# A change to a kernel

A Trainium2 kernel in raw Bass. Each change is traced through the code before it is run; then its result is given, and at the end why.

## The inputs

From the reference program:

~~~python
D_MODEL = 2048
BATCH = 1
SEQ = 256
DEPTH = 1
N_HEADS = 16
QK_NOPE_DIM = 128
QK_ROPE_DIM = 64
QK_HEAD_DIM = QK_NOPE_DIM + QK_ROPE_DIM
V_HEAD_DIM = 128
Q_LORA_RANK = 512
KV_LORA_RANK = 512
ROPE_THETA = 10000.0
Q_BLOCK = 128
POOL_WINDOWS = (2, 4, 8, 16)
POOL_GROUPS = 4
POOL_GROUP_DIM = D_MODEL // 8
POOL_WIDTH = POOL_GROUPS * POOL_GROUP_DIM
N_BRANCHES = 2
D_FF = (8 * D_MODEL + 3 * 256 - 1) // (3 * 256) * 256
EPS = 1e-6
IN_SPLITS = (Q_LORA_RANK, KV_LORA_RANK, QK_ROPE_DIM, POOL_WIDTH, N_BRANCHES * D_MODEL)
D_IN = sum(IN_SPLITS)
CHUNK = 64
SB_HEADS = 8
SB_HEAD_DIM = 128
SB_WIDTH = SB_HEADS * SB_HEAD_DIM
SGU_GROUPS = 8
SGU_GROUP_DIM = 128
SGU_WIDTH = SGU_GROUPS * SGU_GROUP_DIM
SGU_LEN = 128
D_FF_2 = 4 * D_MODEL
IN_COLS = 3 * SB_WIDTH + 2 * SGU_WIDTH + 2 * D_MODEL
_drawn_inputs = setup_inputs
def setup_inputs(seed=0):
    out = dict(first_inputs(seed))
    for name, value in second_inputs(seed + 1).items():
        if name != "x":
            out[name + "_2"] = value
    return out
def setup_inputs(seed=0):
    import zlib
    import numpy as np
    out = dict(_drawn_inputs(seed))
    spreads = {}
    factors = {'attn_norm_g': 4.413,
     'b_gate': 8.0,
     'q_a_norm_g': 8.0,
     'kv_a_norm_g': 8.0,
     'q_norm_g': 8.0,
     'k_norm_g': 8.0,
     'pool_scale': 14.532,
     'ffn_norm_g': 12.816,
     'g_q_2': 200.0,
     'g_k_2': 200.0,
     'sgu_ln_g_2': 38.384,
     'sgu_ln_b_2': 200.0,
     'b_spatial_2': 31.616,
     'g_mix_2': 5.24,
     'g_ff_2': 8.0}
    for name, (base, spread) in spreads.items():
        noise = np.random.default_rng([zlib.crc32(name.encode()), seed]).standard_normal(out[name].shape)
        drawn = base * np.exp(spread * noise) if base else spread * noise
        out[name] = __import__('jax').numpy.asarray(drawn.astype(out[name].dtype))
    for name, factor in factors.items():
        out[name] = (out[name] * factor).astype(out[name].dtype)
    return out
~~~

## The kernel

This version passes the check below. Parts that the changes do not touch are left out, as marked.

~~~python
import numpy as np
import concourse.bass as bass
from concourse import mybir
F32 = mybir.dt.float32
F32R = mybir.dt.float32r
I32 = mybir.dt.int32
ALU = mybir.AluOpType
ACT = mybir.ActivationFunctionType
AX = mybir.AxisListType
P = 128
TOK = 2
S = TOK * P
D = 2048
KC = D // P
N = 512
# ... lines 16 to 39 left out
SPLIT = 4
# ... lines 41 to 56 left out
PLAN = [
# ... lines 58 to 64 left out
    ("ffn_first", 1, [FULL, FULL]),
# ... lines 66 to 71 left out
    ("out2", 1, [FULL] * 4),
    ("ffn2_first", 1, [FULL]),
# ... lines 74 to 76 left out
class At:
    def __init__(self, name, i=0):
        gran = panel = 0
        for stage, turns, panels in PLAN:
            sizes = [k // 2 for k, _ in panels]
            if stage == name:
                break
            gran += turns * sum(sizes)
            panel += turns * len(panels)
        self.i, self.panels = i, panels
        self.gran0, self.panel0 = gran, panel
        self.starts = [sum(sizes[:p]) for p in range(len(sizes) + 1)]
        self.per = self.starts[-1]
        assert turns == 1 or self.per % (2 * RAW) == 0
    def gran(self, p, k=0):
        return self.i * self.per + (self.gran0 + self.starts[p] + k)
    def slot(self, p, k=0):
        return (self.gran0 + self.starts[p] + k) % SPLIT
    def raw_slot(self, p, k=0):
        return (self.gran0 + self.starts[p] + k) // 2 % RAW
    def loads(self, p, k=0):
        return self.i * (16 * self.per // (2 * RAW)) + 16 * ((self.gran0 + self.starts[p] + k) // (2 * RAW) + 1)
    def end(self, p):
        return self.gran(p, self.panels[p][0] // 2)
    def panel(self, p):
        return self.i * len(self.panels) + (self.panel0 + p)
    def pair(self, p):
        return (self.panel0 + p) % 2
def two_blocks(nc, x, positions, attn_norm_g, w_in, b_gate, q_a_norm_g, w_q_b, kv_a_norm_g, w_kv_b,
# ... lines 106 to 117 left out
    lhs_hi = place("lhs_hi", [P, KC, S], F32R)
    lhs_lo = place("lhs_lo", [P, KC, S], F32R)
    raw = place("raw", [P, RAW, 4, N])
    w_hi = place("w_hi", [P, SPLIT, 2, N], F32R)
    w_lo = place("w_lo", [P, SPLIT, 2, N], F32R)
    mix = place("mix", [P, TOK, 2 * D])
# ... lines 124 to 138 left out
    def part(start, *shape):
        size = int(np.prod(shape))
        ap = arena[:, start:start + size]
        if len(shape) == 2:
            return ap.rearrange("p (a b) -> p a b", a=shape[0])
        if len(shape) == 3:
            return ap.rearrange("p (a b c) -> p a b c", a=shape[0], b=shape[1])
        return ap
    gain = part(0, D)
    pool_a = part(2048, 4, 384)
    gain_cq = part(3584, N)
    gain_ckv = part(4096, N)
    junk = part(4608, N)
    q_rows = part(0, TOK, 2, QK)
    k_rows = part(768, TOK, 2, QK)
    v_rows = part(1536, TOK, 2, VDIM)
    q_tn = part(2048, 2, S)
    k_tn = part(2560, 2, S)
    p_t = part(2048, 2, 384)
    q_tr = part(3072, 2, S)
    k_tr = part(3584, 2, S)
    gate_tmp = part(3072, TOK, N)
    probs = part(4096, 2, 384)
    squares = part(4096, TOK, 2, QK)
    rope_a = part(4096, TOK, 2, ROPE)
    rope_b = part(4352, TOK, 2, ROPE)
    gain_q = part(5120, QK)
    gain_k = part(5312, QK)
    bias = part(5504, N)
    act_f = part(2048, TOK, N)
# ... lines 169 to 174 stand in the diff
    z_neg = part(0, 384)
    z_pos = part(384, 384)
    z_abs = part(768, 384)
    att = part(1152, 384)
    k_head = part(1536, S)
    v_head = part(1792, TOK, P)
    gain_qk = mix[:, 0, D:2 * D]
    qk_rows = mix[:, 1, D:D + 1024].rearrange("p (a b) -> p a b", a=TOK)
    qk_sq = mix[:, 1, D + 1024:2 * D].rearrange("p (a b) -> p a b", a=TOK)
    ln_g, ln_b = mix[:, 0, 0:SGU], mix[:, 0, SGU:2 * SGU]
    ws_raw = mix[:, 1, 0:1024].rearrange("p (g j) -> p g j", g=GROUPS)
    ws_t = mix[:, 1, 1024:2048].rearrange("p (g i) -> p g i", g=GROUPS)
    w_grp = act_t[:, 8:16, :].rearrange("p (g c) d -> p g c d", g=4)
    gain_rows = act_t[0:KC, 0, 0:P]
    cq_rows = mix[:, :, D:D + N]
    ckv_rows = mix[:, :, D + N:D + 2 * N]
    u_rows = mix[:, :, D + 2 * N:2 * D]
    ident = con[:, C_ID:C_ID + P]
    causal = con[:, C_CAUSAL:C_CAUSAL + 384]
    after = con[:, C_AFTER:C_AFTER + P]
# ... lines 195 to 209 left out
    sem = nc.alloc_semaphore
# ... lines 211 to 213 left out
    gran_used = sem("gran_used")
# ... lines 215 to 229 left out
    turned = sem("turned")
    lhs_hi_ready = sem("lhs_hi_ready")
    lhs_ready = sem("lhs_ready")
# ... lines 233 to 240 left out
    mix_ones = sem("mix_ones")
    kr_sq = sem("kr_sq")
    gate_in = sem("gate_in")
    gate_out = sem("gate_out")
    q_sq = sem("q_sq")
    kv_sq = sem("kv_sq")
    qk_done = sem("qk_done")
    qk_turned = sem("qk_turned")
    qk_copied = sem("qk_copied")
    scored = sem("scored")
    max_ready = sem("max_ready")
    exp_done = sem("exp_done")
    p_ready = sem("p_ready")
    p_turned = sem("p_turned")
    p_copied = sem("p_copied")
    av_done = sem("av_done")
# ... lines 257 to 262 stand in the diff
    hid_hi_ready = sem("hid_hi_ready")
    hid_lo_ready = sem("hid_lo_ready")
    qk2_sq = sem("qk2_sq")
    qk2_ready = sem("qk2_ready")
    qk2_turned = sem("qk2_turned")
    qk2_copied = sem("qk2_copied")
    gelu_done = sem("gelu_done")
    ln_done = sem("ln_done")
    ws_turned = sem("ws_turned")
    ws_ready = sem("ws_ready")
    sgu_mm = sem("sgu_mm")
    sgu_rows = sem("sgu_rows")
    sgu_turned = sem("sgu_turned")
    keys_copied = sem("keys_copied")
    values_copied = sem("values_copied")
    z_done = sem("z_done")
# ... lines 279 to 286 left out
    def hid_rows(low, c0):
        return low[:, c0:c0 + 4, :].rearrange("p c (t a i) -> p (c t) a i", t=TOK, a=4)
# ... lines 289 to 291 left out
    with block:
        @block.sync
        def _(sp):
            def load(at, p, w, col, row0=0, groups=None):
                kch, n = at.panels[p]
                for g in range(kch // 4) if groups is None else groups:
                    k = 2 * g
                    sp.wait_ge(lo_ready, at.gran(p, k) + 2)
# ... lines 300 to 306 left out
            for b in range(4):
# ... lines 308 to 312 left out
                load(at, 0, w1, COL_POOL, groups=[b])
            for p, col in enumerate((COL_POOL + N, COL_KR, 0, COL_KV)):
                load(at, p + 1, w1, col)
            with sp.Fori(0, 2) as i:
# ... lines 317 to 323 left out
            with sp.Fori(0, (PAIRS - 2) // 2) as i:
# ... lines 325 to 336 left out
            at = At("ffn_first")
# ... lines 338 to 344 left out
            with sp.Fori(0, NB1 - 2) as i:
# ... lines 346 to 352 left out
            with sp.Fori(0, 2) as i:
# ... lines 354 to 359 left out
            with sp.Fori(0, 4) as i:
                load(At("mix2", i), 0, w_ob_2[0], i * N)
                load(At("mix2", i), 1, w_oa_2[0], i * N)
            for p in range(4):
                load(At("out2"), p, w_out_2[0], p * N)
            load(At("ffn2_first"), 0, w_ff1_2[0], 0)
# ... lines 366 to 369 left out
            with sp.Fori(0, NB2 - 2) as i:
# ... lines 371 to 381 left out
        def _(pool):
# ... lines 383 to 394 left out
            to_all(gain_ckv, kv_a_norm_g[0], "cq")
            pool.dma_start(pool_a, pool_mats).then_inc(loaded["pool"], 16)
            pool.dma_start(w_grp, w_pool_grp[0].rearrange("g (c p) d -> p g c d", p=P)
                           ).then_inc(loaded["pool"], 16)
            pool.wait_ge(low_turned, 4)
            nc.gpsimd.memset(mix[:, :, D:2 * D], 1.0).then_inc(mix_ones, 1)
            to_all(bias, b_gate[0, 0:N], "bias")
            with pool.Fori(1, PAIRS) as u:
                pool.wait_ge(bias_used, u)
                to_all(bias, b_gate[0, bass.ds(u * N, N)], "bias")
            def move_hid(b, first=False):
                pool.wait_ge(hid_flipped, b + 1)
                if not first:
                    pool.wait_ge(hid_lo_ready, b)
                pool.sem_inc(hid_moving, 1)
                for f in range(4):
# ... lines 411 to 418 stand in the diff
            pool.wait_ge(side_go, 2)
            to_all(gain, g_mix_2[0], "gain")
            to_all(gain_qk[:, 0:SB], g_q_2[0].rearrange("h d -> (h d)"), "qk2")
            to_all(gain_qk[:, SB:2 * SB], g_k_2[0].rearrange("h d -> (h d)"), "qk2")
            pool.wait_ge(side_go, 3)
            to_all(ln_g, sgu_ln_g_2[0], "ln")
            to_all(ln_b, sgu_ln_b_2[0], "ln")
# ... lines 426 to 431 stand in the diff
        def _(act):
            def hi(at, p, k0, k1, after_panel=None):
                for k in range(k0, k1):
                    width = at.panels[p][1] if after_panel is None else after_panel
                    act.wait_ge(raw_loaded[at.raw_slot(p, k)], at.loads(p, k))
                    act.wait_ge(gran_used, at.gran(p, k) + 1)
                    h = (at.gran0 + at.starts[p] + k) % 2
                    nc.scalar.activation(w_hi[:, at.slot(p, k), :, 0:width],
                                         raw[:, at.raw_slot(p, k), 2 * h:2 * h + 2, 0:width],
                                         ACT.Copy).then_inc(hi_ready, 1)
            def panel_done(at, p):
                act.wait_ge(gran_used, at.end(p) + SPLIT)
            def root(n_before, dst, src):
                act.wait_ge(ms_ready, n_before + 1)
                nc.scalar.activation(dst, src, ACT.Sqrt).then_inc(rms_ready, 1)
            def squares_of(b, at=None, p=None):
                if at is not None:
                    act.wait_ge(evac_done, at.panel(p) + 1 + EVAC_CREDIT)
                for t in range(TOK):
                    nc.scalar.activation(mix[:, 1, 2 * D - N:2 * D], xres[:, t, b * N:(b + 1) * N],
                                         ACT.Square, accum_out=x_ss[:, t, b:b + 1])
                    act.drain()
                if b == 3:
                    act.sem_inc(sumsq, 1)
# ... lines 456 to 462 stand in the diff
                nc.scalar.activation(lhs_hi[:, 4 * kq:4 * kq + 4, t * P:(t + 1) * P],
                                     aux[:, p % 4, :].rearrange("p (c t) -> p c t", c=4),
                                     ACT.Copy).then_inc(lhs_hi_ready, 1)
            def pieces(r, kq, free=None):
                piece(r, 2 * kq, free)
                piece(r, 2 * kq + 1, free)
            def scaled_pieces(kq):
                for p in (2 * kq, 2 * kq + 1):
                    t = p % 2
                    act.wait_ge(scaled, p + 1)
# ... lines 473 to 486 stand in the diff
                pieces(r, 3, at.gran(p, 8) + SPLIT)
                hi(nxt, 0, 6, 8)
            act.sem_inc(gran_used, SPLIT)
            at = At("in")
            for b in range(4):
                scaled_pieces(b)
                hi(at, 0, 2 * b, 2 * b + 2)
                if b:
                    act.wait_ge(x_loaded[b - 1], 16)
                    squares_of(b - 1)
            act.wait_ge(x_loaded[3], 16)
            squares_of(3)
            hi(at, 1, 0, 2)
            x_norm(0)
            hi(at, 1, 2, 8)
            act.wait_ge(angles, 1)
# ... lines 503 to 513 left out
            for p in range(2, 5):
# ... lines 515 to 526 left out
                if p == 4:
                    for b in range(4):
                        act.wait_ge(pool_mm, b + 1)
                        nc.scalar.activation(act_t[:, 2 * b:2 * b + 2, :],
                                             aux[:, b, :].rearrange("p (c t) -> p c t", c=2), ACT.Copy)
                    act.drain().then_inc(pool_out, 1)
            nxt = At("pool")
            hi(nxt, 0, 0, 4)
            for j in range(8):
                act.wait_ge(pool_mm, 4 + j // 2 + 1)
                act.wait_ge(loaded["cols"], 32)
                nc.scalar.activation(low_hi[:, j, :], aux[:, j // 2, (j % 2) * S:(j % 2 + 1) * S], ACT.Copy,
# ... lines 539 to 541 left out
            with act.Fori(0, 2) as i:
# ... lines 543 to 545 left out
            def turned_low():
                for q in range(4):
                    act.wait_ge(low_turned, q + 1)
                    c0, t = 4 * (q // 2), q % 2
                    nc.scalar.activation(low_hi[:, c0:c0 + 4, t * P:(t + 1) * P],
                                         aux[:, q, :].rearrange("p (c t) -> p c t", c=4),
                                         ACT.Copy).then_inc(low_hi_ready, 1)
            def attend_a(u):
                root(u + 2, inv, inv)
            def attend_b(u):
                act.wait_ge(qk_turned, u)
                nc.scalar.activation(q_tn, aux[:, 0, :].rearrange("p (h t) -> p h t", h=2), ACT.Copy)
                nc.scalar.activation(k_tn, aux[:, 1, :].rearrange("p (h t) -> p h t", h=2), ACT.Copy)
                nc.scalar.activation(q_tr[0:ROPE], aux[0:ROPE, 2, :].rearrange("p (h t) -> p h t", h=2),
                                     ACT.Copy)
                nc.scalar.activation(k_tr[0:ROPE], aux[0:ROPE, 3, :].rearrange("p (h t) -> p h t", h=2),
                                     ACT.Copy)
# ... lines 563 to 572 left out
            def attend_d(u):
                act.wait_ge(p_turned, u)
                nc.scalar.activation(p_t, aux[:, 2:4, 0:384], ACT.Copy).then_inc(p_copied, 1)
            def attend_e(u):
                act.wait_ge(av_done, u)
                nc.scalar.activation(act_t[:, bass.ds(u * 2 - 2, 2), :],
                                     aux[:, 0, :].rearrange("p (h t) -> p h t", h=2), ACT.Copy
# ... lines 580 to 584 left out
            def rows_kv(at, p, u):
# ... lines 586 to 589 left out
                nc.scalar.activation(v_rows, kv[:, :, :, NOPE:NOPE + VDIM], ACT.Copy)
# ... lines 591 to 621 left out
            with act.Fori(0, (PAIRS - 2) // 2) as i:
# ... lines 623 to 639 left out
            bridge(1, at, 5, At("out"))
            at, nxt = At("out"), At("ffn_first")
# ... lines 642 to 646 left out
            bridge(2, at, 3, nxt, lambda: squares_of(2, at, 2))
            squares_of(3, at, 3)
            def hid_turn(b, c0=0):
                act.wait_ge(hid_moved, b * 256 + 256)
                nc.scalar.activation(hid_rows(low_hi, c0), hid_t.rearrange("p a n i -> p n a i"),
                                     ACT.Copy).then_inc(hid_hi_ready, 1)
# ... lines 653 to 659 left out
            at = At("ffn_first")
# ... lines 661 to 678 left out
            with act.Fori(0, NB1 - 2) as i:
                block(At("ffn", i), i)
            at, nxt = At("ffn_last"), At("in2")
# ... lines 682 to 684 left out
            pieces(3, 0)
            hi(at, 6, 8, 10)
            squares_of(1, at, 7)
            pieces(3, 1)
            hi(at, 6, 10, 12)
            squares_of(2, at, 8)
            pieces(3, 2)
            hi(nxt, 0, 4, 6)
            squares_of(3, at, 9)
            pieces(3, 3)
            hi(nxt, 0, 6, 8)
            at = At("in2")
            def values2(at, p):
                panel_done(at, p)
                for t in range(TOK):
                    nc.scalar.activation(vb[:, t, (p - 8) * N:(p - 7) * N], pairs[at.pair(p)][:, t, :],
                                         ACT.Copy, scale=x_inv[:, t:t + 1])
                act.drain().then_inc(gelu_done, 1)
            def next_key(head):
                nc.scalar.activation(k_head, qk_t[:, bass.ds(head + 8, 1), :].rearrange("p a t -> p (a t)"),
                                     ACT.Copy)
# ... lines 706 to 709 left out
            for p in range(1, 10):
                panel_done(at, p - 1)
                src = pairs[at.pair(p - 1)]
                if p <= 4:
# ... lines 714 to 721 left out
                    for t in range(TOK):
                        act.wait_ge(qk2_turned, 2 * p + t - 1)
                        nc.scalar.activation(qk_t[:, 4 * p - 4:4 * p, t * P:(t + 1) * P],
                                             aux[:, t, :].rearrange("p (c t) -> p c t", c=4),
                                             ACT.Copy).then_inc(qk2_copied, 1)
                    hi(at, p, 10, 12)
                elif p <= 8:
# ... lines 729 to 733 left out
                    if p == 6:
                        act.wait_ge(ws_turned, 1)
                        for b in range(2):
                            nc.scalar.activation(ws_t[:, 4 * b:4 * b + 4, :],
                                                 aux[:, b, :].rearrange("p (g i) -> p g i", g=4), ACT.Copy)
# ... lines 739 to 741 left out
                else:
                    values2(at, 8)
                    hi(at, 9, 4, 6)
                    for b in range(4):
                        act.wait_ge(sgu_turned, b + 1)
                        nc.scalar.activation(act_t[:, 2 * b:2 * b + 2, :],
                                             aux[:, b, :].rearrange("p (c t) -> p c t", c=2), ACT.Copy)
# ... lines 749 to 751 left out
            def head2(at, p, head, last=False):
# ... lines 753 to 758 left out
                nc.scalar.activation(v_head, vb[:, :, bass.ds(head * P, P)], ACT.Copy)
# ... lines 760 to 766 left out
                if last:
                    for kq in range(3):
                        act.wait_ge(gran_used, at.gran(p, 2 * kq + 2) + SPLIT)
# ... lines 770 to 775 left out
                for t in range(TOK):
                    nc.scalar.activation(mix[:, t, bass.ds(head * N, N)], pairs[at.pair(p)][:, t, :],
# ... lines 778 to 780 left out
                nc.scalar.activation(act_t[:, bass.ds(head + 8, 1), :].rearrange("p a t -> p (a t)"),
                                     aux[:, 2, 0:S], ACT.Copy)
                act.drain().then_inc(av_stored, 1)
            with act.Fori(0, SB_HEADS // 2 - 1) as i:
# ... lines 785 to 790 left out
            with act.Fori(1, 3) as i:
                hi(At("mix2", i), 0, 4, 12)
            bridge(4, At("mix2", 3), 0, At("out2"))
            at, nxt = At("out2"), At("ffn2_first")
# ... lines 795 to 799 left out
            bridge(5, at, 3, nxt, lambda: squares_of(2, at, 2))
            squares_of(3, at, 3)
            at = At("ffn2_first")
# ... lines 803 to 817 left out
            with act.Fori(0, NB2 - 2) as i:
# ... lines 819 to 823 left out
        def _(dve):
            v = nc.vector
            def lo(at, p, k0, k1, width=None):
                for k in range(k0, k1):
                    n = at.panels[p][1] if width is None else width
                    h = (at.gran0 + at.starts[p] + k) % 2
                    dve.wait_ge(hi_ready, at.gran(p, k) + 1)
                    v.tensor_tensor(w_lo[:, at.slot(p, k), :, 0:n],
                                    raw[:, at.raw_slot(p, k), 2 * h:2 * h + 2, 0:n],
                                    w_hi[:, at.slot(p, k), :, 0:n].bitcast(F32),
                                    ALU.subtract).then_inc(lo_ready, 1)
            def panel_done(at, p):
                dve.wait_ge(gran_used, at.end(p) + SPLIT)
            def inverse_root(n_roots, dst, src, count, between=None):
                v.tensor_scalar(dst, src, 1.0 / count, EPS, ALU.mult, ALU.add).then_inc(ms_ready, 1)
                if between is not None:
                    between()
# ... lines 841 to 848 left out
                dve.sem_inc(x_inv_ready, 1)
            def gained(b):
                c = slice(b * N, (b + 1) * N)
                v.tensor_tensor(mix[:, :, c], xres[:, :, c],
                                gain[:, c].unsqueeze(1).broadcast_to([P, TOK, N]), ALU.mult
                                ).then_inc(rows_ready, 2)
            def pieces(n_hi, kq):
                for p in (2 * kq, 2 * kq + 1):
                    dst = slice(p % 2 * P, (p % 2 + 1) * P)
                    dve.wait_ge(lhs_hi_ready, n_hi + p + 1)
                    v.tensor_tensor(lhs_lo[:, 4 * kq:4 * kq + 4, dst],
                                    aux[:, p % 4, :].rearrange("p (c t) -> p c t", c=4),
                                    lhs_hi[:, 4 * kq:4 * kq + 4, dst].bitcast(F32),
                                    ALU.subtract).then_inc(lhs_ready, 1)
            def refill(n_hi, kq):
                dve.wait_ge(lhs_hi_ready, n_hi + kq + 1)
# ... lines 865 to 880 stand in the diff
                lo(nxt, 0, 6, 8)
            def rope(dst, src, tmp_a, tmp_b, heads):
                def table(t):
                    return t if heads is None else t.unsqueeze(2).broadcast_to([P, TOK, heads, ROPE])
                def halves(ap):
                    if heads is None:
                        return ap[:, :, 0:HALF], ap[:, :, HALF:ROPE]
                    return ap[:, :, :, 0:HALF], ap[:, :, :, HALF:ROPE]
                c, s = table(cosd[:]), table(sind[:])
                v.tensor_tensor(tmp_a, src, c, ALU.mult)
                v.tensor_tensor(halves(tmp_b)[0], halves(src)[1], halves(s)[0], ALU.mult)
                v.tensor_tensor(halves(tmp_b)[1], halves(src)[0], halves(s)[1], ALU.mult)
                dve.drain()
                v.tensor_tensor(dst, tmp_a, tmp_b, ALU.add)
                dve.drain()
            def rope_angles():
# ... lines 897 to 931 left out
            for b in range(4):
                for p in (2 * b, 2 * b + 1):
                    dve.wait_ge(turned, p + 1)
                    v.tensor_tensor(mix[:, p % 2, b * N:(b + 1) * N].rearrange("p (c t) -> p c t", c=4),
# ... lines 936 to 938 left out
                for p in (2 * b, 2 * b + 1):
                    t = p % 2
                    dve.wait_ge(lhs_hi_ready, p + 1)
                    v.tensor_tensor(lhs_lo[:, 4 * b:4 * b + 4, t * P:(t + 1) * P],
                                    mix[:, t, b * N:(b + 1) * N].rearrange("p (c t) -> p c t", c=4),
                                    lhs_hi[:, 4 * b:4 * b + 4, t * P:(t + 1) * P].bitcast(F32),
                                    ALU.subtract).then_inc(lhs_ready, 1)
# ... lines 946 to 986 left out
            nxt = At("pool")
            lo(nxt, 0, 0, 4)
            for j in range(8):
                dve.wait_ge(low_hi_ready, j // 2 * 2 + 2)
                v.scalar_tensor_tensor(low_lo[:, j, :], aux[:, j // 2, (j % 2) * S:(j % 2 + 1) * S],
                                       cols[:, j:j + 1], low_hi[:, j, :].bitcast(F32),
                                       ALU.mult, ALU.subtract).then_inc(low_ready, 1)
# ... lines 994 to 996 left out
            with dve.Fori(0, 2) as i:
                at = At("pool", i)
                for p in range(2):
                    lo(at, p, 4, 8)
                    panel_done(at, p)
                    v.tensor_copy(mix[:, :, bass.ds(i * (2 * N) + p * N, N)], pairs[at.pair(p)][:]
                                  ).then_inc(evac_done, 1)
            def turned_low():
                for q in range(4):
                    dve.wait_ge(low_hi_ready, 8 + q + 1)
                    c0, t = 4 * (q // 2), q % 2
                    v.tensor_tensor(low_lo[:, c0:c0 + 4, t * P:(t + 1) * P],
                                    aux[:, q, :].rearrange("p (c t) -> p c t", c=4),
                                    low_hi[:, c0:c0 + 4, t * P:(t + 1) * P].bitcast(F32),
                                    ALU.subtract).then_inc(low_ready, 1)
# ... lines 1012 to 1047 left out
            def sub(at, p, u, has_last, last=False):
# ... lines 1049 to 1078 left out
                m = mix[:, :, bass.ds(u * N, N)]
# ... lines 1080 to 1094 left out
            with dve.Fori(0, (PAIRS - 2) // 2) as i:
# ... lines 1096 to 1098 left out
            def add_branch(pair, col):
                a = mix[:, :, bass.ds(col + D, N)]
                m = mix[:, :, bass.ds(col, N)]
# ... lines 1102 to 1104 left out
                dve.drain().then_inc(rows_ready, 2)
            def add_x(at, p, col, pair=None):
                panel_done(at, p)
                xs = xres[:, :, col:col + N]
                ps = pairs[at.pair(p) if pair is None else pair][:]
                v.tensor_tensor(xs, xs, ps, ALU.add)
                dve.drain().then_inc(evac_done, 1)
            at = At("attn_o")
            attend_a(PAIRS)
            attend_b(PAIRS)
            lo(at, 0, 4, 10)
            attend_c(PAIRS)
            lo(at, 0, 10, 14)
            dve.sem_inc(evac_done, 2)
            dve.wait_ge(av_stored, PAIRS)
            refill(8, 3)
            dve.sem_inc(side_go, 1)
# ... lines 1122 to 1151 stand in the diff
                                hid_rows(low_hi, c0).bitcast(F32), ALU.subtract).then_inc(hid_lo_ready, 1)
            def flip_hid(b):
                if b is not None:
                    dve.wait_ge(hid_moved, b * 256)
                v.transpose(hid_x.rearrange("p f n i -> p n f i"),
                            hid.rearrange("p t (c d) -> p c t d", c=4)).then_inc(hid_flipped, 1)
            def silu_gate(at, p, b):
                dve.wait_ge(act_ready, b + 1)
                for t in range(TOK):
                    v.scalar_tensor_tensor(hid[:, t, :], pairs[at.pair(p)][:, t, :], x_inv[:, t:t + 1],
                                           act_f[:, t, :], ALU.mult, ALU.mult)
                dve.drain().then_inc(evac_done, 1)
            def times_up(at, p, b):
                panel_done(at, p)
                for t in range(TOK):
                    v.scalar_tensor_tensor(hid[:, t, :], pairs[at.pair(p)][:, t, :], x_inv[:, t:t + 1],
# ... lines 1168 to 1173 left out
            at = At("ffn_first")
# ... lines 1175 to 1194 left out
            with dve.Fori(0, NB1 - 2) as i:
                block(At("ffn", i), i)
            at, nxt = At("ffn_last"), At("in2")
            block(at, NB1 - 2, True)
            dve.wait_ge(loaded["gain"], 32)
            for j in range(4):
# ... lines 1201 to 1203 left out
                if j:
                    pieces(28, j - 1)
            lo(nxt, 0, 4, 6)
            pieces(28, 3)
            lo(nxt, 0, 6, 8)
# ... lines 1209 to 1252 left out
            for t in range(TOK):
                v.tensor_scalar(vs[:, t, :], vs[:, t, :], ln_mv[:, 2 * t:2 * t + 1], ln_inv[:, t:t + 1],
                                ALU.subtract, ALU.mult)
# ... lines 1256 to 1280 left out
            def head2(at, p, head, last=False):
# ... lines 1282 to 1288 left out
                v.tensor_tensor(z_neg, z_neg, z_abs, ALU.subtract)
# ... lines 1290 to 1295 left out
                v.tensor_tensor(z_neg, z_neg, aux[:, 1, 0:384], ALU.subtract).then_inc(log_a, 1)
# ... lines 1297 to 1309 left out
            with dve.Fori(0, SB_HEADS // 2 - 1) as i:
                for p in range(2):
                    head2(At("gates2", i), p, i * 2 + p)
            for p in range(2):
                head2(At("gates2_last"), p, SB_HEADS - 2 + p, p == 1)
            at = At("mix2")
            dve.wait_ge(av_stored, 2 * PAIRS)
            def mix_turn(at, i):
                m = mix[:, :, bass.ds(i * N, N)]
                panel_done(at, 0)
                v.tensor_tensor(m, m, pairs[at.pair(0)][:], ALU.mult)
                dve.drain().then_inc(evac_done, 1)
            dve.sem_inc(side_go, 1)
            refill(36, 3)
            lo(at, 0, 4, 8)
            mix_turn(at, 0)
# ... lines 1326 to 1344 stand in the diff
                for t in range(TOK):
                    v.scalar_tensor_tensor(hid[:, t, :], src[:, t, :], x_inv[:, t:t + 1], act_f[:, t, :],
                                           ALU.mult, ALU.mult)
                dve.drain().then_inc(evac_done, 1)
                dve.sem_inc(hid_ready, 1)
                flip_hid(b)
            lo(at, 0, 8, 12)
            x_norm(5, 18)
            relu_square(at, NB1, pairs[at.pair(0)][:])
            def block2(at, i, last=False):
                lo(at, 0, 4, 8)
                lo(at, 1, 0, 2)
                hid_turn(i + NB1)
                lo(at, 1, 2, 4)
                relu_square(at, i + (NB1 + 1), third)
                for j in range(4):
# ... lines 1361 to 1364 left out
            with dve.Fori(0, NB2 - 2) as i:
# ... lines 1366 to 1373 left out
        def _(pe):
            def group(at, p, g, left, c0, ps, start, stop):
                kch, n = at.panels[p]
                hi_t, lo_t = left
                for h in range(2):
                    k = 2 * g + h
                    pe.wait_ge(lo_ready, at.gran(p, k) + 1 + LO_CREDIT)
# ... lines 1381 to 1391 left out
                    mm.then_inc(gran_used, 1)
            def bank_free(at, p):
                pe.wait_ge(evac_done, at.panel(p) - 1 + EVAC_CREDIT)
            def gemm(at, p, left, c0=0, groups=None, ps=None, start=True, stop=True):
                ps = pairs[at.pair(p)] if ps is None else ps
                kch = at.panels[p][0]
                groups = range(kch // 4) if groups is None else groups
                if groups[0] == 0:
                    bank_free(at, p)
                for g in groups:
                    group(at, p, g, left, c0, ps, start, stop)
            wide, low = (lhs_hi, lhs_lo), (low_hi, low_lo)
            def turn(dst, src):
                return nc.tensor.transpose(dst, src, ident[0:src.shape[0], :])
            def pieces(r, f, kq):
                pe.wait_ge(rows_ready, 8 * r + 2 * kq + 2)
                for p in (2 * kq, 2 * kq + 1):
                    if p >= 4:
                        pe.wait_ge(lhs_ready, 8 * f + p - 3)
                    for c in range(4):
                        ins = turn(aux[:, p % 4, c * P:(c + 1) * P],
                                   mix[:, p % 2, (4 * kq + c) * P:(4 * kq + c + 1) * P])
                    ins.then_inc(turned, 1)
            def gemm_after(at, f, left, c0=0, r=None, ps=None):
                for g in range(4):
                    pe.wait_ge(lhs_ready, 8 * f + 2 * g + 2)
# ... lines 1418 to 1428 stand in the diff
                    if p == 3:
                        pe.wait_ge(gain_t_ready, 1)
                    if p >= 4:
                        pe.wait_ge(scaled, p - 3)
                    for c in range(4):
                        ins = turn(aux[:, p % 4, c * P:(c + 1) * P],
                                   xres[:, p % 2, (4 * kq + c) * P:(4 * kq + c + 1) * P])
                    ins.then_inc(turned, 1)
            pe.wait_ge(ident_loaded, 16)
            pe.wait_ge(loaded["gain_rows"], 16)
            nc.tensor.transpose(aux[:, 3, 0:KC], gain_rows, ident[0:KC, 0:KC]).then_inc(gain_turned, 1)
            at = At("in")
            x_pieces(0)
            for g in range(4):
                if g < 3:
                    x_pieces(g + 1)
                pe.wait_ge(lhs_ready, 2 * g + 2)
                gemm(at, 0, wide, groups=[g])
            for p in range(1, 4):
                gemm(at, p, wide)
# ... lines 1449 to 1458 left out
            gemm(at, 4, wide)
# ... lines 1460 to 1468 left out
            with pe.Fori(0, 2) as i:
                for p in range(2):
                    for g in range(2):
                        pe.wait_ge(low_ready, 4 * g + 4)
                        gemm(At("pool", i), p, low, groups=[g])
# ... lines 1474 to 1515 left out
            def sub(at, p, u, has_last):
                gemm(at, p, wide, groups=[0, 1])
# ... lines 1518 to 1521 left out
                gemm(at, p, wide, groups=[2])
                if has_last:
                    score(u)
                gemm(at, p, wide, groups=[3])
# ... lines 1526 to 1529 left out
                gemm(at, p + 1, low)
                if has_last:
                    values(u)
                gemm(at, p + 2, low, 4)
            sub(At("heads_first"), 0, 0, False)
            with pe.Fori(0, (PAIRS - 2) // 2) as i:
                for s in range(2):
                    sub(At("heads", i), 3 * s, i * 2 + (1 + s), True)
            sub(At("heads_last"), 0, PAIRS - 1, True)
            at = At("attn_o")
            pe.wait_ge(lhs_ready, 10)
            gemm(at, 0, wide, groups=[0], stop=False)
            pe.wait_ge(lhs_ready, 12)
            gemm(at, 0, wide, groups=[1], stop=False)
            turn_qk(PAIRS)
            pe.wait_ge(lhs_ready, 14)
            gemm(at, 0, wide, groups=[2], stop=False)
            score(PAIRS)
            gemm(at, 1, wide, groups=[0], stop=False)
            turn_p(PAIRS)
            gemm(at, 1, wide, groups=[1], stop=False)
            values(PAIRS)
            gemm(at, 1, wide, groups=[2], stop=False)
            pe.wait_ge(lhs_ready, 16)
# ... lines 1554 to 1565 stand in the diff
            def block(at, i, last=False):
                gemm(at, 0, wide)
                gemm(at, 1, wide)
                pe.wait_ge(hid_lo_ready, i + 1)
                for j in range(4):
                    gemm(at, 2 + j, low)
            with pe.Fori(0, NB1 - 2) as i:
                block(At("ffn", i), i)
            at = At("ffn_last")
            block(at, NB1 - 2, True)
            pe.wait_ge(hid_lo_ready, NB1)
            for j in range(4):
                gemm(at, 6 + j, low, 4)
                if j:
                    pieces(3, 4, j - 1)
            at = At("in2")
            gemm_after(at, 4, wide, 0, 3)
# ... lines 1583 to 1611 left out
            for p in range(1, 10):
                gemm(at, p, wide, groups=[0])
# ... lines 1614 to 1617 left out
                gemm(at, p, wide, groups=[1, 2])
# ... lines 1619 to 1622 left out
                gemm(at, p, wide, groups=[3])
            def head2(at, p, head):
# ... lines 1625 to 1630 left out
                gemm(at, p, wide, groups=[0, 1])
# ... lines 1632 to 1635 left out
                gemm(at, p, wide, groups=[2, 3])
# ... lines 1637 to 1640 left out
                                 ).then_inc(av_done, 1)
            with pe.Fori(0, SB_HEADS // 2 - 1) as i:
                for p in range(2):
                    head2(At("gates2", i), p, i * 2 + p)
            for p in range(2):
                head2(At("gates2_last"), p, SB_HEADS - 2 + p)
            at = At("mix2")
            for g in range(2):
                pe.wait_ge(lhs_ready, 8 * 5 + 2 * g + 2)
                gemm(at, 0, wide, 0, [g])
            for g in range(2):
                pe.wait_ge(lhs_ready, 8 * 5 + 2 * g + 6)
                gemm(at, 1, wide, 8, [g])
            with pe.Fori(1, 3) as i:
                gemm(At("mix2", i), 0, wide)
                gemm(At("mix2", i), 1, wide, 8)
# ... lines 1657 to 1669 stand in the diff
                gemm(at, 0, wide, ps=third)
                pe.wait_ge(hid_lo_ready, i + (NB1 + 1))
                for j in range(4):
                    gemm(at, 1 + j, low, ps=pairs[j % 2])
            with pe.Fori(0, NB2 - 2) as i:
                block2(At("ffn2", i), i)
            at = At("ffn2_last")
            block2(at, NB2 - 2, True)
            pe.wait_ge(hid_lo_ready, NB1 + NB2)
            for j in range(4):
                gemm(at, 5 + j, low, 4, ps=pairs[j % 2])
_INS = ["x", "positions", "attn_norm_g", "w_in", "b_gate", "q_a_norm_g", "w_q_b", "kv_a_norm_g",
        "w_kv_b", "q_norm_g", "k_norm_g", "w_attn_o", "w_pool_grp", "pool_scale", "w_pool_o", "w_out",
        "ffn_norm_g", "w_ffn_gate", "w_ffn_up", "w_ffn_down", "g_mix_2", "w_in_2", "g_q_2", "g_k_2",
        "sgu_ln_g_2", "sgu_ln_b_2", "w_spatial_2", "b_spatial_2", "w_oa_2", "w_ob_2", "w_out_2",
        "g_ff_2", "w_ff1_2", "w_ff2_2"]
# ... lines 1686 to 1700 left out
        lo = np.maximum(dst + 1 - w, 0)
# ... lines 1702 to 1719 left out
~~~

## The check

Each version is built for the chip and then run in the instruction-level simulator with its race detector on. The run must end, and the outputs must be finite and agree with the reference within bounds. A version can fail by a data race, a semaphore race, a deadlock, NaN or inf, wrong values, a read of memory that it has not written, or a refusal by the build. The simulator fills memory that was never written with NaN and refuses most reads of bytes that still belong to an earlier tile. The race detector takes semaphore waits and drains, with what follows from them, as order. Queue order serves between TensorE's matmuls and transposes, except in the row-tile case below; on another engine it does not order a compute instruction's write after an earlier compute instruction's read, whatever the distance. It also counts as data races, when nothing orders them, two engines on one PSUM bank and 32-partition quadrant, reads included; two matmuls from different row tiles of one tiling mode into one bank and quadrant; and two Pool instructions in which different Q7 cores both read or both write the same 16 partitions, the cores being counted from each operand's start partition. A wait on an engine's compute instruction covers its earlier compute instructions. Most reads of SBUF or PSUM bytes last written under another tensor's name are refused, padding included.

## Change 1, to the kernel above

~~~diff
--- before.py
+++ after.py
@@ -169,6 +169,9 @@
     hid = part(3072, TOK, N)
     hid_x = part(4096, 4, 4 * TOK, 32)
     hid_t = part(5120, 4, 4 * TOK, 32)
+    turn_x = [hid_x, part(2048, 4, 4 * TOK, 32)]
+    turn_t = [hid_t, part(3072, 4, 4 * TOK, 32)]
+    BLOCKS = [(r, f, kq) for r, f in ((1, 2), (2, 3), (4, 6), (5, 7)) for kq in range(3)]
     vs = part(0, TOK, SGU)
     us = part(2048, TOK, SGU)
     vb = part(4096, TOK, SB)
@@ -257,6 +260,8 @@
     av_stored = sem("av_stored")
     act_ready = sem("act_ready")
     hid_ready = sem("hid_ready")
+    row_flipped = sem("row_flipped")
+    row_moved = sem("row_moved")
     hid_flipped = sem("hid_flipped")
     hid_moving = sem("hid_moving")
     hid_moved = sem("hid_moved")
@@ -411,8 +416,19 @@
                     for a in range(4):
                         pool.dma_start(hid_t[f * 32:(f + 1) * 32, a], hid_x[a * 32:(a + 1) * 32, f]
                                        ).then_inc(hid_moved, 16)
+            def move_rows(n):
+                pool.wait_ge(row_flipped, n + 1)
+                if n >= 2:
+                    r, f, kq = BLOCKS[n - 2]
+                    pool.wait_ge(lhs_ready, 8 * f + 2 * kq + 2)
+                for f in range(4):
+                    for a in range(4):
+                        pool.dma_start(turn_t[n % 2][f * 32:(f + 1) * 32, a],
+                                       turn_x[n % 2][a * 32:(a + 1) * 32, f]).then_inc(row_moved, 16)
             pool.wait_ge(side_go, 1)
             to_all(gain, ffn_norm_g[0], "gain")
+            for n in range(6):
+                move_rows(n)
             move_hid(0, True)
             with pool.Fori(1, NB1) as b:
                 move_hid(b)
@@ -426,6 +442,8 @@
             pool.dma_start(ws_raw, w_spatial_2[0].rearrange("g i j -> i g j")).then_inc(loaded["ln"], 16)
             pool.wait_ge(side_go, 4)
             to_all(gain, g_ff_2[0], "gain")
+            for n in range(6, 12):
+                move_rows(n)
             with pool.Fori(NB1, NB1 + NB2) as b:
                 move_hid(b)
         @block.scalar
@@ -456,7 +474,7 @@
             def x_norm(n_roots):
                 root(n_roots, x_inv, x_inv)
             def piece(r, p, free=None):
-                act.wait_ge(turned, 8 * r + p + 1)
+                act.wait_ge(turned, {1: 3, 2: 5, 3: 13, 4: 15, 5: 17}[r] + p)
                 if free is not None:
                     act.wait_ge(gran_used, free)
                 kq, t = p // 2, p % 2
@@ -473,14 +491,21 @@
                     nc.scalar.activation(lhs_hi[:, 4 * kq:4 * kq + 4, t * P:(t + 1) * P],
                                          mix[:, t, kq * N:(kq + 1) * N].rearrange("p (c t) -> p c t", c=4),
                                          ACT.Copy).then_inc(lhs_hi_ready, 1)
+            def moved_block(n, kq, free):
+                act.wait_ge(row_moved, 256 * n + 256)
+                act.wait_ge(gran_used, free)
+                nc.scalar.activation(hid_rows(lhs_hi, 4 * kq), turn_t[n % 2].rearrange("p a n i -> p n a i"),
+                                     ACT.Copy).then_inc(lhs_hi_ready, 2)
             def refill(kq):
                 nc.scalar.activation(lhs_hi[:, 4 * kq:4 * kq + 4, :], act_t[:, 4 * kq:4 * kq + 4, :],
                                      ACT.Copy).then_inc(lhs_hi_ready, 1)
             def bridge(r, at, p, nxt, between=None):
-                for kq in range(3):
+                n = BLOCKS.index((r, {1: 2, 2: 3, 4: 6, 5: 7}[r], 0))
+                for kq in range(2):
                     hi(at, p, 4 + 2 * kq, 6 + 2 * kq)
-                    pieces(r, kq, at.gran(p, 2 * kq + 2) + SPLIT)
-                hi(at, p, 10, 12)
+                    moved_block(n + kq, kq, at.gran(p, 2 * kq + 2) + SPLIT)
+                hi(at, p, 8, 12)
+                moved_block(n + 2, 2, at.gran(p, 6) + SPLIT)
                 if between is not None:
                     between()
                 hi(nxt, 0, 4, 6)
@@ -865,16 +890,26 @@
                 c = slice(4 * kq, 4 * kq + 4)
                 v.tensor_tensor(lhs_lo[:, c, :], act_t[:, c, :], lhs_hi[:, c, :].bitcast(F32),
                                 ALU.subtract).then_inc(lhs_ready, 2)
-            def bridge(n_hi, at, p, nxt, last_rows, between=None):
+            def flip_rows(n):
+                if n >= 2:
+                    dve.wait_ge(row_moved, 256 * n - 256)
+                kq = BLOCKS[n][2]
+                v.transpose(turn_x[n % 2].rearrange("p f n i -> p n f i"),
+                            mix[:, :, kq * N:(kq + 1) * N].rearrange("p t (c d) -> p c t d", c=4)
+                            ).then_inc(row_flipped, 1)
+            def moved_block(n_hi, n, kq):
+                dve.wait_ge(lhs_hi_ready, n_hi + 2 * kq + 2)
+                v.tensor_tensor(hid_rows(lhs_lo, 4 * kq), turn_t[n % 2].rearrange("p a n i -> p n a i"),
+                                hid_rows(lhs_hi, 4 * kq).bitcast(F32), ALU.subtract).then_inc(lhs_ready, 2)
+            def bridge(n_hi, n, at, p, nxt, last_rows, between=None):
                 lo(at, p, 4, 6)
-                pieces(n_hi, 0)
+                moved_block(n_hi, n, 0)
                 lo(at, p, 6, 8)
                 if between is not None:
                     between()
-                pieces(n_hi, 1)
-                lo(at, p, 8, 10)
-                pieces(n_hi, 2)
-                lo(at, p, 10, 12)
+                moved_block(n_hi, n + 1, 1)
+                lo(at, p, 8, 12)
+                moved_block(n_hi, n + 2, 2)
                 last_rows()
                 lo(nxt, 0, 4, 6)
                 pieces(n_hi, 3)
@@ -1122,30 +1157,37 @@
             lo(at, 0, 14, 18)
             panel_done(at, 2)
             add_branch(at.pair(2), 0)
+            flip_rows(0)
             lo(at, 0, 18, 20)
             panel_done(at, 3)
             add_branch(at.pair(3), N)
+            flip_rows(1)
             lo(at, 0, 20, 28)
             panel_done(at, 4)
             add_branch(at.pair(4), 2 * N)
+            flip_rows(2)
             def last_branch():
                 panel_done(at, 5)
                 add_branch(at.pair(5), 3 * N)
-            bridge(12, at, 5, At("out"), last_branch)
-            def out_panels(at, nxt, n_hi, n_gains):
+            bridge(12, 0, at, 5, At("out"), last_branch)
+            def out_panels(at, nxt, n_hi, n, n_gains):
                 lo(at, 0, 8, 12)
                 add_x(at, 0, 0)
                 dve.wait_ge(loaded["gain"], 16 * n_gains)
                 gained(0)
+                dve.drain()
+                flip_rows(n)
                 for p in range(1, 3):
                     lo(at, p, 4, 12)
                     add_x(at, p, p * N)
                     gained(p)
+                    dve.drain()
+                    flip_rows(n + p)
                 def last_block():
                     add_x(at, 3, 3 * N)
                     gained(3)
-                bridge(n_hi, at, 3, nxt, last_block)
-            out_panels(At("out"), At("ffn_first"), 20, 1)
+                bridge(n_hi, n, at, 3, nxt, last_block)
+            out_panels(At("out"), At("ffn_first"), 20, 3, 1)
             def hid_turn(b, c0=0):
                 dve.wait_ge(hid_hi_ready, b + 1)
                 v.tensor_tensor(hid_rows(low_lo, c0), hid_t.rearrange("p a n i -> p n a i"),
@@ -1326,19 +1368,21 @@
             lo(at, 0, 8, 12)
             panel_done(at, 1)
             add_branch(at.pair(1), 0)
-            with dve.Fori(1, 3) as i:
+            flip_rows(6)
+            for i in range(1, 3):
                 at = At("mix2", i)
                 lo(at, 0, 4, 8)
                 mix_turn(at, i)
                 lo(at, 0, 8, 12)
                 panel_done(at, 1)
                 add_branch(at.pair(1), i * N)
+                flip_rows(6 + i)
             at = At("mix2", 3)
             def last_mix():
                 panel_done(at, 1)
                 add_branch(at.pair(1), 3 * N)
-            bridge(40, at, 0, At("out2"), last_mix, lambda: mix_turn(at, 3))
-            out_panels(At("out2"), At("ffn2_first"), 48, 3)
+            bridge(40, 6, at, 0, At("out2"), last_mix, lambda: mix_turn(at, 3))
+            out_panels(At("out2"), At("ffn2_first"), 48, 9, 3)
             at = At("ffn2_first")
             def relu_square(at, b, src):
                 dve.wait_ge(act_ready, b + 1)
@@ -1418,11 +1462,6 @@
                     gemm(at, 0, left, c0, [g], ps)
                     if g == 1:
                         pieces(r, f, 3)
-            def last_panel(at, p, r, f):
-                for g in range(4):
-                    gemm(at, p, wide, groups=[g])
-                    if g < 3:
-                        pieces(r, f, g)
             def x_pieces(kq):
                 pe.wait_ge(x_loaded[kq], 16)
                 for p in (2 * kq, 2 * kq + 1):
@@ -1554,12 +1593,11 @@
             for p in range(2):
                 gemm(at, 2 + p, wide, KC - 4, start=False)
             gemm(at, 4, wide)
-            last_panel(at, 5, 1, 2)
+            gemm(at, 5, wide)
             at = At("out")
             gemm_after(at, 2, wide, 0, 1)
-            for p in range(1, 3):
+            for p in range(1, 4):
                 gemm(at, p, wide)
-            last_panel(at, 3, 2, 3)
             at = At("ffn_first")
             gemm_after(at, 3, wide, 0, 2)
             gemm(at, 1, wide)
@@ -1657,13 +1695,10 @@
             at = At("mix2", 3)
             for kq in range(4):
                 gemm(at, kq // 2, wide, kq // 2 * 8, [kq % 2])
-                if kq < 3:
-                    pieces(4, 6, kq)
             at = At("out2")
             gemm_after(at, 6, wide, 0, 4)
-            for p in range(1, 3):
+            for p in range(1, 4):
                 gemm(at, p, wide)
-            last_panel(at, 3, 5, 7)
             at = At("ffn2_first")
             gemm_after(at, 7, wide, 0, 5)
             def block2(at, i, last=False):
~~~

### Trace

1. Hunks in order.
 - Arena views: `turn_x[0]=hid_x` (4096-5120), `turn_x[1]` (2048-3072), `turn_t[0]=hid_t` (5120-6144), `turn_t[1]` (3072-4096); `BLOCKS` lists 12 (r, f, kq).
 - New semaphores `row_flipped`, `row_moved`.
 - Pool: `move_rows(n)`, 16 DMAs per block; n 0-5 after `side_go` 1, n 6-11 after `side_go` 4.
 - ACT: `piece` uses a new base for `turned`; new `moved_block`; `bridge` uses it for kq 0-2.
 - DVE: `flip_rows`, `moved_block`, `bridge`; calls after `add_branch` and `gained`; the mix2 loop is unrolled.
 - PE: `last_panel` goes; the kq 0-2 transposes go from the attn_o, out, mix2 and out2 tails.

2. `turned` count. `x_pieces` gives 8. Round 1 now turns only kq 3, so p=6 gives 9 and 3+6=9. Round 2: 11 = 5+6. Round 3 turns all eight, 13-20, and 13+0=13. Round 4: 21 = 15+6. Round 5: 23 = 17+6. The table fits.

3. `lhs_hi_ready` and `lhs_ready`. Each moved block adds 2 to both, as two pieces did. The DVE wait `n_hi + 2 * kq + 2` gives n_hi+2, +4, +6, and `pieces(n_hi, 3)` then waits n_hi+7 and +8. PE's `8 * f + 2 * g + 2` still names the whole block g. PE's `pieces` for kq 3 waits `8*f + 3` and `8*f + 4`, which block 1 meets. Aux banks 2 and 3 have no newer reader, since the earlier turns went away. The totals hold.

4. Layout. The transpose puts token block a and feature block f of chunk-and-token n into `turn_x[a*32.., f, n]`. The DMA moves [a, f] to `turn_t[f*32.., a]`. The partition is then feature f*32+j and the free index is (a, n, i). `hid_rows(lhs_hi, 4*kq)` names (c t), a, i in the same order. For kq=1 the chunks are 4-7, fed by `mix` columns 512-1023. The values fit. The operands are FP32 in SBUF, and DMA moves the data between blocks of 32 partitions, which the DVE's 32×32 transpose cannot.

5. Overwriting of `lhs_hi`. Block kq waits `at.gran(p, 2*kq+2) + SPLIT`, which is PE's use of group kq in the last panel; kq=2 gives `gran(p, 6)`. `lhs_lo` follows through `lhs_hi_ready`. In mix2, granules 0-3 are panel 0 and 4-7 panel 1, so the count runs on. It closes.

6. Could the bridge deadlock? ACT runs `hi` 4-5, block 0, `hi` 6-7, block 1, `hi` 8-11, block 2. `hi` at k=11 needs granule 7 used, and PE's last panel no longer waits on any rows. Block 2's move waits `lhs_ready` 8*2+0+2 = 18, given by DVE's block 0, which precedes DVE's block 2. `flip_rows(2)` waits `row_moved` 256, from block 0's DMAs, which need only `row_flipped` 1 and `side_go` 1. `flip_rows(3)` waits 512. No cycle shows.

7. Sources and arena reuse. `add_branch` ends in a drain, and `gained` is followed by an added `dve.drain()`, so the transpose reads settled `mix`. For flip 0, `av_stored` PAIRS has already been waited, so the attention users of 2048-6144 are behind it. For flip 6, `av_stored` 2*PAIRS stands before `mix_turn`, which covers `vb`. `hid` and `act_f` come back after the bridges, behind `lhs_ready` and `lhs_hi_ready`. It holds as far as the printed lines go.

8. `row_moved`. Every block adds 16 × 16 = 256 to this one semaphore. The waits are ACT's `row_moved >= 256 * n + 256` and DVE's `256 * n - 256`. Question: when the wait for 256 passes, must the 256 be block 0's? `move_rows(0)` issues 16 DMAs after `row_flipped` 1. `move_rows(1)` waits only `row_flipped` 2, because `if n >= 2:` skips the other wait. On the DVE, `flip_rows(1)` also skips its `row_moved` wait (`n >= 2`). Between the flips stand `lo(at, 0, 18, 20)`, `panel_done(at, 3)` and `add_branch(...)`. These depend on weight granules and PE, none on `row_moved`; ACT's first `row_moved` wait is in the bridge at panel 5, later. So nothing orders block 1's issue behind block 0's completion.

9. The consequence in numbers. Pool may have 32 DMAs in flight on one semaphore. Suppose block 0's DMAs have given 240 and block 1's have given 16. The count is 256, `flip_rows(2)` passes, and it rewrites `turn_x[0]` while the last DMA of block 0 may still read it. ACT's `moved_block(0, ...)` passes likewise and may read a stale strip of `turn_t[0]`. The Trainium skill's DMA page says that DMAs are not ordered by sharing a queue or engine, and that two in flight on one semaphore can let an earlier threshold pass early; it asks for one semaphore per in-flight slot. Both blocks share the one here.

10. Does a later wait repair it? `move_rows(2)` waits `lhs_ready` 18, which itself comes after the suspect wait for 256. Blocks 1 and 2 then overlap too, since 18 says nothing of 512, so the wait for 512 has the same flaw. Blocks 9-11 in out2 repeat it. By contrast, `move_hid` waits `hid_lo_ready` b before the next block, and that follows a wait on the whole previous block; `hid_moved` therefore never has two blocks outstanding.

11. Weighing. Counts, layout and progress hold. The one fault is that waits on `row_moved` can be met by increments of different blocks, with no order on any schedule between blocks 0 and 1. The semaphore race is the root; a data race on `turn_x[0]` or `turn_t[0]` follows from it. The forecast is that the race detector reports the semaphore first, at `row_moved`.

Verdict before the run: it fails with a semaphore race (chance of passing: 10 in 100).

### Result

The version failed with a semaphore race.

~~~text
SemaphoreRace: DVE (I-4295) waits for semaphore $165 row_moved >= 256, which can be met by Pool (I-905) (incremented it to 16), Pool (I-906) (incremented it to 32), Pool (I-907) (incremented it to 48), Pool (I-908) (incremented it to 64), Pool (I-909) (incremented it to 80), Pool (I-910) (incremented it to 96), Pool (I-911) (incremented it to 112), Pool (I-912) (incremented it to 128), Pool (I-913) (incremented it to 144), Pool (I-914) (incremented it to 160), Pool (I-915) (incremented it to 176), Pool (I-916) (incremented it to 192), Pool (I-917) (incremented it to 208), Pool (I-918) (incremented it to 224), Pool (I-919) (incremented it to 240), Pool (I-920) (incremented it to 256) and also by Pool (I-922) (incremented it to 272), Pool (I-923) (incremented it to 288), Pool (I-924) (incremented it to 304), Pool (I-925) (incremented it to 320), Pool (I-926) (incremented it to 336), Pool (
~~~

## Trying a fix

Steps 8 and 9 found it: `row_moved >= 256` can be met by block 0 (I-905 to I-920) or block 1 (I-922 onward; message cut). Each buffer parity needs its own semaphore, keeping two moves in flight; `256 * n` must become a count per parity in both waiters.

~~~diff
--- before.py
+++ after.py
@@ -262,5 +262,5 @@
     hid_ready = sem("hid_ready")
     row_flipped = sem("row_flipped")
-    row_moved = sem("row_moved")
+    row_moved = [sem("row_moved_0"), sem("row_moved_1")]
     hid_flipped = sem("hid_flipped")
     hid_moving = sem("hid_moving")
@@ -425,5 +425,5 @@
                     for a in range(4):
                         pool.dma_start(turn_t[n % 2][f * 32:(f + 1) * 32, a],
-                                       turn_x[n % 2][a * 32:(a + 1) * 32, f]).then_inc(row_moved, 16)
+                                       turn_x[n % 2][a * 32:(a + 1) * 32, f]).then_inc(row_moved[n % 2], 16)
             pool.wait_ge(side_go, 1)
             to_all(gain, ffn_norm_g[0], "gain")
@@ -493,5 +493,5 @@
                                          ACT.Copy).then_inc(lhs_hi_ready, 1)
             def moved_block(n, kq, free):
-                act.wait_ge(row_moved, 256 * n + 256)
+                act.wait_ge(row_moved[n % 2], 256 * (n // 2) + 256)
                 act.wait_ge(gran_used, free)
                 nc.scalar.activation(hid_rows(lhs_hi, 4 * kq), turn_t[n % 2].rearrange("p a n i -> p n a i"),
@@ -893,5 +893,5 @@
             def flip_rows(n):
                 if n >= 2:
-                    dve.wait_ge(row_moved, 256 * n - 256)
+                    dve.wait_ge(row_moved[n % 2], 256 * (n // 2))
                 kq = BLOCKS[n][2]
                 v.transpose(turn_x[n % 2].rearrange("p f n i -> p n f i"),
~~~

Block n + 2 shares block n's semaphore. Its DMAs wait for a `row_flipped` that follows the DVE's wait for block n, and for an `lhs_ready` that follows ACT's wait, so no later increment is unordered with either. The six blocks of a parity end at 1536. One more semaphore is allocated. The residual risk is an arena overlap or a left-out line that the first message hid. Chance of passing: 85 in 100.

The patched version passed the check.

The pass bears out the cause and shows no second fault in the simulator; the patched version was not run on a chip. The patch cures the fault: each parity counts its own blocks, and adjacent blocks may still be in flight together. It adds no wait and gives up no part of the change, only one more semaphore. The printed lines show no other place to mend.

## Why change 1 failed

The deciding rule is in the Trainium skill's DMA page: two DMAs in flight on one semaphore can pass an earlier threshold early, and the page reports stale reads from it on trn2. An increment that a `>=` wait does not count is safe when it is ordered after the wait or after the increments that the wait counted.

Before the change these rows needed no DMA: TensorE turned them into `aux`, and `turned` was raised by one engine in its own order. A chip could be harmed by a stale `turn_t[0]`, or by `turn_x[0]` rewritten while still read; neither was run on a chip.

The trace in hindsight. Step 8 decided it, with step 9 giving the consequence; the message confirms that increments of both blocks can meet the wait. Step 10 holds; besides the blocks that it names, blocks 3-5 in out and 6-8 in mix2 use the same semaphore and waits. Steps 6 and 7 leaned partly on left-out lines; the patched version's pass found no deadlock or race there in the simulator. Step 9's data race was not reported.

To carry over. When a double-buffered DMA stage is added, check whether the second buffer's DMAs can be issued before the first's full count is waited for; if so, one shared semaphore cannot tell the two apart.
